# A change to a kernel

A Trainium2 kernel in raw Bass. Each change is traced through the code before it is run; then its result is given, and at the end why.

## The inputs

From the reference program:

~~~python
D_MODEL = 1024
BATCH = 1
SEQ = 512
DEPTH = 2
CHUNK = 64
N_EVEN = (DEPTH + 1) // 2
N_ODD = DEPTH // 2
EPS = 1e-6
POOL_WIDTH = D_MODEL // 2
POOL_WINDOWS = (2, 4, 8, 16)
POOL_N_GROUPS = len(POOL_WINDOWS)
POOL_GROUP = POOL_WIDTH // POOL_N_GROUPS
ATT_HEAD_DIM = 64
ATT_HEADS = (D_MODEL // 2) // ATT_HEAD_DIM
ATT_WIDTH = ATT_HEADS * ATT_HEAD_DIM
ATT_PREV_CHUNKS = 8
REL_CLIP = 256
MIX_IN = POOL_WIDTH + 3 * ATT_WIDTH
MIX_OUT = POOL_WIDTH + ATT_WIDTH
SSM_EXPAND = 2
SSM_D_INNER = SSM_EXPAND * D_MODEL
SSM_HEAD_DIM = 64
SSM_HEADS = SSM_D_INNER // SSM_HEAD_DIM
SSM_GROUPS = 8
SSM_HEADS_PER_GROUP = SSM_HEADS // SSM_GROUPS
SSM_D_STATE = 128
SSM_D_CONV = 4
SSM_CONV_DIM = SSM_D_INNER + 2 * SSM_GROUPS * SSM_D_STATE
SSM_IN = SSM_D_INNER + SSM_CONV_DIM + SSM_HEADS
DT_MIN = 0.001
DT_MAX = 0.1
MOE_GROUPS = 4
MOE_EXPERTS_PER_GROUP = 8
MOE_EXPERTS = MOE_GROUPS * MOE_EXPERTS_PER_GROUP
MOE_TOP_K = 2
MOE_D_FF = D_MODEL // 8
CTX_LEN = 256
GRID_W = 64
def setup_inputs(seed=0):
    out = dict(first_inputs(seed))
    for name, value in second_inputs(seed + 1).items():
        if name != "x":
            out[name + "_2"] = value
    return out
def setup_inputs(seed=0):
    import zlib
    import numpy as np
    out = dict(_drawn_inputs(seed))
    spreads = {}
    factors = {'rel_bias': 3.024,
     'ssm_conv_b': 3.513,
     'moe_b_group': 4.255,
     'moe_b_expert': 4.02,
     'cf_conv_b_2': 8.0,
     'cf_ln_b_2': 8.0,
     'att_sink_2': 8.0}
    for name, (base, spread) in spreads.items():
        noise = np.random.default_rng([zlib.crc32(name.encode()), seed]).standard_normal(out[name].shape)
        drawn = base * np.exp(spread * noise) if base else spread * noise
        out[name] = jnp.asarray(drawn.astype(out[name].dtype))
    for name, factor in factors.items():
        out[name] = (out[name] * factor).astype(out[name].dtype)
    return out
~~~

## The kernel

This version passes the check below. Parts that the changes do not touch are left out, as marked.

~~~python
from contextlib import ExitStack, contextmanager
import concourse.bass as bass
from concourse import mybir
F32 = mybir.dt.float32
ALU = mybir.AluOpType
ACT = mybir.ActivationFunctionType
AX = mybir.AxisListType.X
P = 128
S = 512
L = 256
D = 1024
KD = D // P
# ... lines 13 to 58 left out
class Count:
    def __init__(self, eng, key, sems, old, new):
        self.eng, self.key, self.sems, self.old, self.new = eng, key, sems, old, new
        self.n, self.local = {}, {}
        self.loop_name, self.i, self.last = None, None, None
    def landing(self, key, name):
        return self._bump(key, 16, name)
    def step(self, name=None):
        return self._bump(self.key, 1, name)
    def _bump(self, key, amount, name):
        book = self.n if self.loop_name is None else self.local
        book[key] = book.get(key, 0) + amount
        at = (key, self.loop_name, book[key])
# ... lines 72 to 74 left out
        if key == self.key:
            self.last = at
        return amount
    def _value(self, at, lag=0):
# ... lines 79 to 85 left out
    def at(self, name, lag=0):
        return self._value(self.old[name], lag) if self.old else 1
    def own(self):
        return self._value(self.last)
# ... lines 90 to 92 left out
    def loop(self, name, count):
        base = dict(self.n)
        self.local, self.last = {}, None
# ... lines 96 to 102 left out
        self.last = (self.key, None, self.n.get(self.key, 0)) if self.n.get(self.key) else None
# ... lines 104 to 134 left out
def program(nc, a, out, upto, old, new):
    ctx = ExitStack()
    with ctx:
# ... lines 138 to 147 left out
        ring = sb("ring", [P, RING, KD, P])
# ... lines 149 to 171 left out
        tensor_done, scalar_done, vector_done, gpsimd_done = (
            sems("tensor_done"), sems("scalar_done"), sems("vector_done"), sems("gpsimd_done"))
# ... lines 174 to 227 left out
        QUAD_SSM = {"B": 0, "x0": 1, "x1": 2, "z0": 3}
# ... lines 229 to 322 left out
        SSM_IN = ("B", "C", "x0", "x1", "z0", "z1")
        def ssm_col(g, n):
            return {"x0": 2048 + 256 * g, "x1": 2048 + 256 * g + P, "B": 4096 + P * g, "C": 5120 + P * g,
                    "z0": 256 * g, "z1": 256 * g + P}[n]
        def ssm_dst(g, n):
            return {"x0": g_x[:, g % 2, 0, :], "x1": g_x[:, g % 2, 1, :], "B": g_bc[:, 0, :], "C": g_bc[:, 1, :]}[n]
        def ssm_chunk(g, n):
            return {"x0": 2 * g, "x1": 2 * g + 1, "B": 16 + g, "C": 24 + g}[n]
# ... lines 331 to 370 left out
        Z_PART = {"x0": (0, S // 2), "x1": (S // 2, S // 2), "c": (S, L)}
# ... lines 372 to 378 left out
        COL = dict(ret_q=0, ret_k=512, ret_v=1024, ret_z=1536, sc_b=2048, sc_c=2560, sc_x=3072, sc_z=3584, cf_a=4096,
                   cf_g=4608, cf_z=5120, att_q=5632, att_k=6144, att_v=6272, att_z=6400, gates=6912)
        ATT_AFTER = [[("att_k", 0), ("att_v", 0)], [("att_q", 0)], [("att_q", 1)], [("att_q", 2), ("att_q", 3)]]
        def in_blocks(l):
# ... lines 383 to 385 left out
            order += [("att_z", c) for c in range(4)]
# ... lines 387 to 437 left out
        def jobname(*x):
            return ("job",) + x
# ... lines 440 to 463 left out
        def _(eng):
# ... lines 465 to 468 left out
            def job(*name):
                name = jobname(*name)
                if pe.loop_name is None:
                    b = st["j"] % BANKS
                    st["j"] += 1
                    if b in held:
                        eng.wait_ge(pe.doer(("free",) + held[b]), pe.at(("free",) + held[b]))
                else:
                    l = st["l"]
                    b = (st["j"] + l) % BANKS
                    st["l"] += 1
                    if b in st["in"]:
                        eng.wait_ge(pe.doer(("free",) + st["in"][b]), pe.at(("free",) + st["in"][b]))
                    else:
                        last = old.get(("lastjobs", pe.loop_name), {})
                        if b in last:
                            eng.wait_ge(pe.doer(("free",) + last[b]), pe.at(("free",) + last[b], lag=1))
                    st["in"][b] = name
                held[b] = name
                new[("bank", name)] = b
                return psum[:, b, :], ("full",) + name
# ... lines 490 to 496 left out
            def linear(name, rhs, nk=KD, x=True, c=False, w=None, co=S, ready=None):
                parts = ([("x", 0, S)] if x else []) + ([("c", co, L)] if c else [])
                ws = [take() for _ in range((nk + 7) // 8)] if w is None else w
                for pi, (tag, o, n) in enumerate(parts):
                    b, full = job(*name, tag)
                    for k in range(nk):
                        if ready is not None:
                            eng.wait_ge(vector_done, pe.at(("h" if tag == "x" else "hc", ready, k)))
                        mm = nc.tensor.matmul(b[:, 0:n], ws[k // 8][0][:, k % 8, :], rhs(k)[:, o:o + n],
                                              start=(k == 0), stop=(k == nk - 1))
                    names = [full]
                    if pi == len(parts) - 1:
                        names += [w_[1] for w_ in ws]
                    mm.then_inc(tensor_done, pe.step(names))
            def pair(a, b, src, ready=None):
                nb = blocks(a)
                wa, used_a = take(a)
                wb, used_b = take(b)
                def product(bank_, lhs, rhs, start, name):
                    for k in range(kd_):
                        mm = nc.tensor.matmul(flat(bank_, nb), lhs[:, k, :], rhs(k), start=(start and k == 0),
                                              stop=(k == kd_ - 1), skip_group_check=True)
                    mm.then_inc(tensor_done, pe.step(name))
                kd_ = depth(a)
                T_ = T_by if a[0] == "by" else T_sum
                low = lambda h: lambda k: halved(src[:, k, :], h, nb)
                high = lambda h: lambda k: halved(src[:, kd_ + k, :], h, nb)
                total = lambda j: lambda k: flat(T_[:, j, k, :], nb)
                s = lambda j: sum_tile(a)[:, kd_ * j:kd_ * j + kd_, :]
                x, x_full = job(*b, "0")
                if ready == "m":
# ... lines 528 to 546 stand in the diff
                eng.wait_ge(vector_done, pe.at(("S3", a)))
                if ready:
                    eng.wait_ge(vector_done, pe.at(("T3", ready, a[1])))
                product(x, wb[:, 0:kd_, :], low(1), False, ("P7", a))
                eng.wait_ge(scalar_done, pe.at(("copy_3", a)))
                eng.wait_ge(vector_done, pe.at(("S4", a)))
                product(z, s(2), high(1), False, ("P3", a))
                eng.wait_ge(vector_done, pe.at(("C22", a)))
                if ready:
                    eng.wait_ge(vector_done, pe.at(("T4", ready, a[1])))
                product(x, wb[:, kd_:2 * kd_, :], total(2), False, [x_full, used_a, used_b])
            quads = {}
            def quad_part(q, kp):
                if kp == 0:
                    quads[q] = job("quad", q)
                    eng.wait_ge(vector_done, pe.at("csilu"))
                b, full = quads[q]
                ws = [take() for _ in range(4)]
                for kk in range(2):
                    k = 2 * kp + kk
                    for j in range(4):
                        w = ws[j][0].rearrange("p k n -> p (k n)")[:, S * kk:S * kk + S]
                        mm = nc.tensor.matmul(b[32 * j:32 * j + 32, :], csilu[:, int(q >= 6), k, :], w,
                                              start=(k == 0), stop=(k == KD - 1), skip_group_check=True)
                mm.then_inc(tensor_done, pe.step([w_[1] for w_ in ws] + ([full] if kp == 3 else [])))
            def quad_turn(q):
                n = 8 if q >= 6 else 4
                eng.wait_ge(scalar_done, pe.at(("quad_rows", q)))
# ... lines 575 to 579 left out
            def norm_sum(name, src_n=KD, c=False, x=True):
# ... lines 581 to 590 left out
                for k in range(src_n):
# ... lines 592 to 600 left out
                    last = [("sq_used", name, k)]
                    if k == src_n - 1:
                        last.append(bc[1] if c else bx[1])
                    mm.then_inc(tensor_done, pe.step(last))
# ... lines 605 to 722 left out
            for c in range(16):
                if c in QUAD_INA:
                    quad_part(*QUAD_INA[c])
                linear(("inA", c), lambda k: hT[:, k, :], ready="n1_0" if c == 0 else None)
# ... lines 727 to 789 left out
            if stage_on(3):
# ... lines 791 to 834 left out
                for g in range(7):
                    ssm_scores(g)
                    for n in SSM_IN:
# ... lines 838 to 840 left out
                        if n in ("x0", "x1"):
# ... lines 842 to 888 left out
            if stage_on(6):
                eng.wait_ge(small_landed, pe.at("small"))
                for l in range(2 if upto > 6 else 1):
# ... lines 892 to 911 left out
                    for c in range(4):
# ... lines 913 to 917 left out
                        linear(("cf_g", l, c), h_, c=cx, ready=("b2", l) if c == 0 else None)
# ... lines 919 to 930 left out
                    def z_job(c, tag):
                        if tag == "x0":
# ... lines 933 to 935 left out
                        return job("att_z", l, c, tag)
# ... lines 937 to 1028 left out
                    pair(*todo[0], hT, ready="h")
# ... lines 1030 to 1054 left out
                    for i in BY_ORDER:
                        for c in (0, 2, 4, 6):
# ... lines 1057 to 1060 left out
                            pair(*todo[n + 1], br[:, 4 * i:4 * i + 4, :], ready=("by", i) if c == 0 else None)
                            n += 2
                    for j in range(4):
                        pair(*todo[50 + j], mrg, ready="m" if j == 0 else None)
# ... lines 1065 to 1077 left out
        def _(eng):
# ... lines 1079 to 1108 left out
            def moe(l):
                for e in range(EXPERTS):
                    if e >= HELD:
                        eng.wait_ge(tensor_done, sp.at(("step_done", l, (e - HELD) // 2)))
                    elif e < 2:
                        if e == 0:
                            eng.wait_ge(tensor_done, sp.at(("full",) + jobname("cT", KD - 1)) if l == 0 else sp.at(("step_done", 0, ORDER[-1])))
                    elif e == 2:
                        eng.wait_ge(tensor_done, sp.at(("full",) + jobname("out" + "AM"[l], 0, "x")))
                    elif e == 4:
                        eng.wait_ge(tensor_done, sp.at(("full",) + jobname("route", l)))
                    elif e == 5:
                        eng.wait_ge(tensor_done, sp.at(("full",) + jobname("h_tok", l, 3, 1)))
# ... lines 1122 to 1152 left out
            if stage_on(6):
                for l in range(2 if upto > 6 else 1):
                    w = a["w_in_2"][l]
                    for n, c in in_blocks(l):
                        if l == 0 and (n, c) == ("att_z", 0):
# ... lines 1158 to 1175 left out
        def _(eng):
# ... lines 1177 to 1187 left out
            def evac(job_, out_, n=S, rows=None, name=None):
                j = jobname(*job_)
                eng.wait_ge(tensor_done, ac.at(("full",) + j))
# ... lines 1191 to 1193 left out
            def tanh_half(job_, out_, n=S, name=None):
                j = jobname(*job_)
                eng.wait_ge(tensor_done, ac.at(("full",) + j))
# ... lines 1197 to 1214 left out
            def inv_root(name, div, eps, x=True, c=False):
# ... lines 1216 to 1218 left out
                for tag, o, n in parts:
                    j = jobname("ss", name, tag)
                    eng.wait_ge(tensor_done, ac.at(("full",) + j))
# ... lines 1222 to 1250 left out
            def quad_out(q):
                if q:
                    eng.wait_ge(tensor_done, ac.at(("full",) + jobname("turn", q - 1)))
# ... lines 1254 to 1270 left out
            for c in range(4):
                j = jobname("vtA", c)
                eng.wait_ge(tensor_done, ac.at(("full",) + j))
# ... lines 1274 to 1286 left out
            for h in range(8):
                for t in range(4):
                    j = jobname("ptA", h, t)
                    eng.wait_ge(tensor_done, ac.at(("full",) + j))
                    if h >= 1:
                        eng.wait_ge(tensor_done, ac.at(("full",) + jobname("oA", h - 1)))
# ... lines 1293 to 1302 left out
            def moe(l):
# ... lines 1304 to 1311 left out
                def rows_copy(i):
                    for half in range(2):
                        j = jobname("rowsT", l, i, half)
                        eng.wait_ge(tensor_done, ac.at(("full",) + j))
# ... lines 1316 to 1331 left out
            if stage_on(3):
# ... lines 1333 to 1357 left out
                def z_gate(g, zz):
                    if g >= 1:
                        eng.wait_ge(vector_done, ac.at(("yz", g - 1, zz)))
                    j = jobname("ssm", g, f"z{zz}", "x")
                    eng.wait_ge(tensor_done, ac.at(("full",) + j))
# ... lines 1363 to 1374 left out
                for g in range(8):
                    for t in range(3):
                        j = jobname("cb", g, t)
                        eng.wait_ge(tensor_done, ac.at(("full",) + j))
# ... lines 1379 to 1389 left out
                    if g < 7:
                        conv_tanh(g + 1, "x0")
# ... lines 1392 to 1400 left out
            if stage_on(4):
# ... lines 1402 to 1407 left out
                j = jobname("ss", ("b2", 0), "c")
                eng.wait_ge(tensor_done, ac.at(("full",) + j))
# ... lines 1410 to 1413 left out
            if stage_on(5):
# ... lines 1415 to 1421 left out
                j = jobname("ss", "fin1", "x")
                eng.wait_ge(vector_done, ac.at(("rstd_used", ac_prev["r"])))
                ac_prev["r"] = ("b2", 0)
                eng.wait_ge(tensor_done, ac.at(("full",) + j))
# ... lines 1426 to 1432 left out
            if stage_on(6):
# ... lines 1434 to 1441 left out
                def z_tanh_halves(z, order):
# ... lines 1443 to 1446 left out
                    for tag in order:
                        j = jobname(*z, tag)
                        eng.wait_ge(ac.doer(("full",) + j), ac.at(("full",) + j))
                        act(halved(zt(n), int(tag), nb), flat(bank(j), nb), ACT.Tanh, scale=0.5).then_inc(scalar_done, ac.step(("zt", n, tag)))
                def copies(a, b):
                    w = blocks(a) * P
                    last = before(a)
                    x, z = bank(jobname(*b, "0")), bank(jobname(*a, "1"))
                    eng.wait_ge(tensor_done, ac.at(("P1", a)))
                    if last:
                        eng.wait_ge(vector_done, ac.at(("C22", last)))
                    copy(part_sum[:, 0, 0:w], x[:, 0:w]).then_inc(scalar_done, ac.step(("copy_1", a)))
                    eng.wait_ge(tensor_done, ac.at(("P6", a)))
                    if last:
                        eng.wait_ge(vector_done, ac.at(("C12", last)))
                    copy(part_sum[:, 1, 0:w], x[:, 0:w]).then_inc(scalar_done, ac.step(("copy_2", a)))
                    eng.wait_ge(tensor_done, ac.at(("P5", a)))
                    eng.wait_ge(vector_done, ac.at(("C11", a)))
                    copy(part_sum[:, 0, 0:w], z[:, 0:w]).then_inc(scalar_done, ac.step(("copy_3", a)))
                def evac_half(b):
                    dst, name = pair_dst(b)
                    nb = blocks(("ret_k",) + b[1:]) if b[0] == "ret_v" else blocks(b)
                    j = jobname(*b, "0")
                    eng.wait_ge(tensor_done, ac.at(("full",) + j))
                    copy(halved(dst, 0, nb), flat(bank(j), nb)).then_inc(scalar_done, ac.step([("free",) + j, name + ("0",)]))
                for l in range(2 if upto > 6 else 1):
# ... lines 1473 to 1478 left out
                    for c in range(4):
# ... lines 1480 to 1484 left out
                        for tag, o, w in parts(cx, CO):
                            j = jobname("cf_g", l, c, tag)
                            eng.wait_ge(tensor_done, ac.at(("full",) + j))
# ... lines 1488 to 1506 left out
                    def z_part_out(some):
                        for c, tag in some:
                            o, w = Z_PART[tag]
                            j = jobname("att_z", l, c, tag)
                            eng.wait_ge(tensor_done, ac.at(("full",) + j))
                            act(zt(16 * l + c)[:, o:o + w], bank(j)[:, 0:w], ACT.Tanh, scale=0.5).then_inc(scalar_done, ac.step())
                            copy(br[:, c, o:o + w], bank(j)[:, 0:w]).then_inc(scalar_done, ac.step([("free",) + j, ("att_z", l, c)]))
# ... lines 1514 to 1517 left out
                    for r, (n, j) in enumerate(rounds):
# ... lines 1519 to 1521 left out
                        if r >= 1:
                            eng.wait_ge(tensor_done, ac.at(("full",) + jobname("av", l, *rounds[r - 1])))
                        else:
                            eng.wait_ge(scalar_done, ac.at(("v_tok", l, "c")))
                        for hh in range(4):
                            h = 4 * j + hh
                            for tag, kb, m in (("l", 0, nl), ("x", 3, 2)):
                                if m == 0:
                                    continue
                                jn = jobname("pt2", l, h, n, tag)
                                eng.wait_ge(tensor_done, ac.at(("full",) + jn))
                                copy(pT2[:, kb:kb + m, P * hh:P * (hh + 1)],
                                     bank(jn)[:, 0:P * m].rearrange("p (a b) -> p a b", b=P)).then_inc(scalar_done, ac.step([("free",) + jn, ("ptc2", l, n, h)]))
                        if r + 1 < len(rounds):
                            att_exp(r + 1, *rounds[r + 1])
                        jn = jobname("av", l, n, j)
                        eng.wait_ge(tensor_done, ac.at(("full",) + jn))
                        bv = bank(jn)[0:64, :].rearrange("p (a b n) -> p a b n", a=2, b=2)
                        for half in range(2):
                            copy(br[64 * half:64 * half + 64, 12 + 2 * j:14 + 2 * j, tile_at(n):tile_at(n) + P],
                                 bv[:, :, half, :]).then_inc(scalar_done, ac.step([("free",) + jn, ("att_o", l)]))
                    eng.dma_start(tabs, a["consts"][:, CONST["dplus"][0]:CONST_W - ROUTE_W]).then_inc(tabs_landed, ac.landing("tabs", ("tabs", l)))
                    zn["n"] += 4
                    def ret_tok_c(h):
                        for tag, t0, t1 in (("x", 0, 4), ("c", 4, 6)):
                            evac(("rv_tok", l, h, tag), rv_tok[:, t0:t1, :].rearrange("p a b -> p (a b)"),
                                 n=P * (t1 - t0), name=("rv_tok", l, h))
                    def ret_decay(h):
                        lf, lb = 8 * l + h, 8 * l + 4 + h
                        if h == 0:
                            eng.wait_ge(tabs_landed, ac.at(("tabs", l)))
                            eng.wait_ge(vector_done, ac.at(("att_done", l)))
                        else:
                            eng.wait_ge(vector_done, ac.at(("rctx_used", l, h - 1)))
                        for b_ in range(2):
                            act(rctx[:, b_, :], to_end, ACT.Exp, scale=col("lg", lf),
                                bias=col("lgm", lf) if b_ else col("zero")).then_inc(scalar_done, ac.step())
                            act(rtmp[:, b_, :], to_start, ACT.Exp, scale=col("lg", lb),
                                bias=col("lgp", lb) if b_ else col("zero")).then_inc(scalar_done, ac.step(("rtmp", l, h)))
                    def ret_strip(h):
# ... lines 1562 to 1570 stand in the diff
                    ret_tok_c(0)
                    for h in range(4):
                        copies(*todo[2 * h + 2])
                        if h < 3:
                            z_tanh_halves(("ret_z", l, h + 1), "10")
                        else:
                            eng.wait_ge(vector_done, ac.at(("tabs_used", l)))
                            evac_half(("sc_x", l, 0))
                        for tag, o, w in parts(cx):
                            if h >= 1:
                                eng.wait_ge(vector_done, ac.at(("rnd", l, h - 1, tag)))
                            evac(("ro", l, h, tag), ro[:, o:o + w], n=w, name=("ro_c", l, h, tag))
                        copies(*todo[2 * h + 3])
                        if h < 3:
                            ret_decay(h + 1)
                            evac_half(("ret_v", l, h + 1))
                        else:
                            z_tanh_halves(("sc_z", l, 0), "10")
                        squares(("ret", l, h), lambda k: rnd[:, 0:S], lambda k: eng.wait_ge(vector_done, ac.at(("rnd", l, h, "c" if cx else "x"))),
                                n=1, ctxs=(lambda k: rnd[:, S:S + L]) if cx else None)
                        if h < 3:
                            ret_strip(h + 1)
                            ret_tok_c(h + 1)
                        inv_root(("ret", l, h), P, col("eps"), c=cx)
                    for c in (1, 2, 3):
                        copies(*todo[8 + 2 * c])
                        eng.wait_ge(vector_done, ac.at(("sc_used", l, c - 1)))
                        evac_half(("sc_x", l, c))
                        copies(*todo[9 + 2 * c])
                        z_tanh_halves(("sc_z", l, c), "10")
                    copies(*todo[16])
# ... lines 1602 to 1606 left out
                    copies(*todo[17])
# ... lines 1608 to 1613 left out
                    copies(*todo[18])
                    z_tanh_halves(("cf_z", l, 2), "01")
                    z_tanh_halves(("cf_z", l, 3), "10")
                    def gate_tanh(m, c, i, order):
# ... lines 1618 to 1622 left out
                        for tag in order:
                            j = jobname("gate", l, c, i, tag)
# ... lines 1625 to 1627 left out
                    for i in BY_ORDER:
                        for c in (0, 2, 4, 6):
                            if n:
                                copies(*todo[18 + n])
                            gate_tanh(n, c, i, "01")
                            gate_tanh(n + 1, c + 1, i, "10")
                            copies(*todo[19 + n])
                            n += 2
                    for j in range(4):
                        copies(*todo[50 + j])
# ... lines 1638 to 1642 left out
            for t in range(4):
                for hh in range(2):
                    evac(("res", t, hh), hT_res(t)[:, hh * S:(hh + 1) * S], name=("res_c", t))
        @block.vector
        def _(eng):
            ve = Count(eng, "vector_done", sems, old, new)
            v = nc.vector
            def ts(out_, in0, s1, s2=None, op0=ALU.mult, op1=None):
                if op1 is None:
                    return v.tensor_scalar(out_, in0, s1, None, op0)
                return v.tensor_scalar(out_, in0, s1, s2, op0, op1)
            def tt(out_, in0, in1, op):
                return v.tensor_tensor(out_, in0, in1, op)
            def stt(out_, in0, s, in1, op0=ALU.mult, op1=ALU.mult):
                return v.scalar_tensor_tensor(out_, in0, s, in1, op0, op1)
            def red(out_, in_, op, negate=False):
                return v.tensor_reduce(out_, in_, AX, op, negate=negate)
            def full(*name):
                j = jobname(*name)
                eng.wait_ge(ve.doer(("full",) + j), ve.at(("full",) + j))
                return bank(j), ("free",) + j
            def landed(name):
                slot = old.get(("slot", name), 0)
                eng.wait_ge(weights_landed[slot], ve.at(("landed",) + old.get(("use", name), ("use", 0))))
                return ring[:, slot]
            def w_sums(a, b):
                wa, wb = landed(a), landed(b)
                last = before_sums(a)
                kd_, to = depth(a), sum_tile(a)
                if last:
                    eng.wait_ge(tensor_done, ve.at(("P5", last)))
                tt(to[:, 0:kd_, :], wb[:, 0:kd_, :], wb[:, kd_:2 * kd_, :], ALU.add).then_inc(vector_done, ve.step(("S1", a)))
                eng.wait_ge(vector_done, ve.own())
                tt(to[:, kd_:2 * kd_, :], to[:, 0:kd_, :], wa[:, 0:kd_, :], ALU.subtract).then_inc(vector_done, ve.step(("S2", a)))
                tt(wb[:, 0:kd_, :], wa[:, 0:kd_, :], wb[:, 0:kd_, :], ALU.subtract).then_inc(vector_done, ve.step(("S3", a)))
            def w_sum_4(a, b):
                slot = old.get(("slot", a), 0)
                last = before_sums(a)
                kd_, to = depth(a), sum_tile(a)
                if last:
                    eng.wait_ge(tensor_done, ve.at(("P3", last)))
                eng.wait_ge(vector_done, ve.at(("S2", a)))
                tt(to[:, 2 * kd_:3 * kd_, :], ring[:, slot, kd_:2 * kd_, :], to[:, kd_:2 * kd_, :], ALU.subtract).then_inc(vector_done, ve.step(("S4", a)))
            def combine(a, b, mid=None):
                nb = blocks(a)
                w = nb * P
                nxt = after(a)
                dst, name = pair_dst(a)
                ja0, ja1, jb0, jb1 = jobname(*a, "0"), jobname(*a, "1"), jobname(*b, "0"), jobname(*b, "1")
                eng.wait_ge(tensor_done, ve.at(("P2", a)))
                eng.wait_ge(scalar_done, ve.at(("copy_1", a)))
                to = flat(bank(ja0), nb) if dst is None else halved(dst, 0, nb)
                tt(to, flat(bank(ja0), nb), flat(part_sum[:, 0, :], nb), ALU.add).then_inc(vector_done, ve.step(
                    [("C11", a), ("full",) + ja0 if dst is None else ("free",) + ja0]))
                if mid:
                    mid()
                if nxt:
                    w_sums(*nxt)
                eng.wait_ge(tensor_done, ve.at(("P7", a)))
                eng.wait_ge(scalar_done, ve.at(("copy_3", a)))
                dst_b, name_b = pair_dst(b)
                to = flat(bank(jb1), nb) if dst_b is None else halved(dst_b, 1, nb)
                tt(to, flat(bank(jb0), nb), flat(part_sum[:, 0, :], nb), ALU.add).then_inc(vector_done, ve.step(
                    [("C22", a), ("full",) + jb1 if dst_b is None else name_b + ("1",)]))
                eng.wait_ge(tensor_done, ve.at(("P3", a)))
                to = flat(bank(ja1), nb) if dst is None else halved(dst, 1, nb)
                tt(to, flat(bank(ja1), nb), flat(part_sum[:, 1, :], nb), ALU.add).then_inc(vector_done, ve.step(
                    [("C12", a)] + ([("full",) + ja1] if dst is None else [("free",) + ja1, name])))
                if nxt:
                    w_sum_4(*nxt)
# ... lines 1713 to 1763 left out
            eng.wait_ge(tensor_done, ve.at(("full",) + jobname("xT", KD - 1)))
# ... lines 1765 to 1771 left out
            for g in range(4):
# ... lines 1773 to 1788 left out
                tt(other[:, 0:16], other[:, 16:32], src[:, 16:32], ALU.subtract).then_inc(vector_done, ve.step())
                stt(other[:, 32:16 + S], cur[:, 32:16 + S], 1.0 / WIN[g], src[:, 32:16 + S], ALU.mult, ALU.subtract).then_inc(vector_done, ve.step())
# ... lines 1791 to 1799 left out
            def smA(h):
                eng.wait_ge(bias_landed[h % 2], ve.at(("biasA", h)))
                for t in range(4):
                    b, free = full("scA", h, t)
                    n = P * (t + 1)
                    if h >= 2:
                        eng.wait_ge(tensor_done, ve.at(("full",) + jobname("ptA", h - 2, t)))
# ... lines 1807 to 1844 left out
            def route(l):
# ... lines 1846 to 1856 left out
                tt(r1[:, :, 0:4], G, bc(m, 4), ALU.subtract).then_inc(vector_done, ve.step())
# ... lines 1858 to 1891 left out
                tt(rs_[:, 4, :], rs_[:, 3, :], rs_[:, 2, :], ALU.subtract).then_inc(vector_done, ve.step(("top2", l)))
# ... lines 1893 to 1914 left out
                tt(e_col[0:32, 3:4], e_col[0:32, 2:3], e_col[0:32, 1:2], ALU.subtract).then_inc(vector_done, ve.step())
# ... lines 1916 to 1933 left out
                tt(in_one[:, :, :], passed[:, :, 0:STEPS], passed[:, :, 1:STEPS + 1], ALU.subtract).then_inc(vector_done, ve.step())
# ... lines 1935 to 2001 left out
            if stage_on(3):
# ... lines 2003 to 2016 left out
                def conv_tap(g, n, tap):
                    b, free = full("ssm", g, n, "x")
                    dst, chunk = ssm_dst(g, n), ssm_chunk(g, n)
                    if tap == 3:
                        if n in ("B", "C") and g >= 1:
                            eng.wait_ge(tensor_done, ve.at(("full",) + jobname("cb", g - 1, 3)))
                        if n in ("x0", "x1") and g >= 2:
# ... lines 2024 to 2035 left out
                def z_full(g, zz):
# ... lines 2037 to 2056 left out
                def arg(h, t):
# ... lines 2058 to 2061 left out
                    ts(g_seg[:, h % 4, SOFF[t]:SOFF[t] + S - t * P], acs_b[:, h % 2, t * P:S],
                       dtTok[:, t, 32 + h:33 + h], 0.0, ALU.subtract, ALU.min).then_inc(vector_done, ve.step(("arg", h)))
# ... lines 2064 to 2095 left out
                z_full(0, 0)
                z_full(0, 1)
                for g in range(8):
# ... lines 2099 to 2113 left out
                    if g < 7:
                        conv_beside(g + 1, "x0", None)
                        silu(g + 1, "x0")
# ... lines 2117 to 2125 left out
                    if g < 7:
                        for q in range(4):
                            arg(4 * g + 4, q)
                        z_full(g + 1, 0)
# ... lines 2130 to 2135 left out
                    if g < 7:
                        z_full(g + 1, 1)
# ... lines 2138 to 2168 left out
            if stage_on(6):
# ... lines 2170 to 2172 left out
                stt(col("lg", 0, 16), col("small", 0, 16), 0.0, col("lgt", 0, 16), ALU.min, ALU.subtract).then_inc(vector_done, ve.step())
# ... lines 2174 to 2193 left out
                for l in range(2 if upto > 6 else 1):
# ... lines 2195 to 2247 left out
                    def att_max(r, n, j):
# ... lines 2249 to 2251 left out
                        for hh in range(4):
                            h = 4 * j + hh
                            if r >= 2:
                                pn, pj = rounds[r - 2]
                                eng.wait_ge(tensor_done, ve.at(("full",) + jobname("pt2", l, 4 * pj + hh, pn, "x")))
# ... lines 2257 to 2265 left out
                        sink = col("small", 16 + 8 * l + 4 * j, 4)
                        tt(col("stat", 32 * q, 4), col("stat", 32 * q, 4), sink, ALU.max).then_inc(vector_done, ve.step())
                        eng.wait_ge(vector_done, ve.own())
                        ts(col("stat", 32 * q + 4, 4), col("stat", 32 * q, 4), -1.0).then_inc(vector_done, ve.step())
                        tt(col("stat", 32 * q + 12, 4), sink, col("stat", 32 * q, 4), ALU.subtract).then_inc(vector_done, ve.step(("nm2", l, n, j)))
                    def att_norm(r, n, j):
                        q = r % 2
                        w = P * len(key_tiles(n)) + L
                        eng.wait_ge(scalar_done, ve.at(("es2", l, n, j)))
                        tt(col("stat", 32 * q + 16, 4), col("stat", 32 * q + 8, 4), col("stat", 32 * q + 12, 4), ALU.add).then_inc(vector_done, ve.step())
                        eng.wait_ge(vector_done, ve.own())
                        v.reciprocal(col("stat", 32 * q + 20, 4), col("stat", 32 * q + 16, 4)).then_inc(vector_done, ve.step())
                        eng.wait_ge(vector_done, ve.own())
                        for hh in range(4):
                            pr = pr2[q][:, hh, 0:w]
                            ts(pr, pr, col("stat", 32 * q + 20 + hh)).then_inc(vector_done, ve.step(("pr2", l, n, 4 * j + hh)))
                    att_max(0, *rounds[0])
                    for r, (n, j) in enumerate(rounds):
                        att_norm(r, n, j)
                        if r + 1 < len(rounds):
                            att_max(r + 1, *rounds[r + 1])
                        taps = 3 if cx else 4
                        conv(3, taps * r, taps * r + taps)
                        if r % taps == taps - 1 if cx else r % 2:
                            c = r // 3 if cx else r // 2
                            z = zt(16 * l + c)[:, 0:S + L if cx else S]
                            eng.wait_ge(scalar_done, ve.at(("att_z", l, c)))
# ... lines 2293 to 2298 stand in the diff
                    rows_of = lambda j: T_sum[:, j].rearrange("p k (b n) -> p (k b) n", n=P)
# ... lines 2300 to 2312 stand in the diff
                    eng.wait_ge(vector_done, ve.own())
                    v.memset(col("stat", 0, 1), 0.0).then_inc(vector_done, ve.step(("att_done", l)))
                    def decay(h):
                        lf, lb = 8 * l + h, 8 * l + 4 + h
                        eng.wait_ge(tabs_landed, ve.at(("tabs", l)))
                        eng.wait_ge(vector_done, ve.own())
                        ts(dstrip, dminus, col("lg", lb)).then_inc(vector_done, ve.step())
                        eng.wait_ge(vector_done, ve.own())
                        stt(dstrip, dplus, col("lg", lf), dstrip, ALU.mult, ALU.add).then_inc(vector_done, ve.step(("darg", l, h)))
                        eng.wait_ge(scalar_done, ve.at(("rtmp", l, h)))
                        tt(rctx[:, :, :], rctx[:, :, :], rtmp[:, :, :], ALU.add).then_inc(vector_done, ve.step())
                        eng.wait_ge(scalar_done, ve.at(("dstrip", l, h)))
                        eng.wait_ge(vector_done, ve.own())
                    def ret_weights(h):
                        ks = P ** -0.5
                        for t in range(6):
                            b, free = full("rs", l, h, t)
                            dec = dstrip[:, 384 - P * t:384 - P * t + S] if t < 4 else rctx[:, t - 4, :]
                            stt(rsc[:, t, :], b, ks, dec, ALU.mult, ALU.mult).then_inc(vector_done, ve.step([free, ("rsc", l, h, t)]))
                        if cx:
                            for t in range(2):
                                b, free = full("rs_c", l, h, t)
                                stt(rsc_c[:, t, :], b[:, 0:L], ks, dstrip[:, 384 - P * t:384 - P * t + L], ALU.mult, ALU.mult).then_inc(vector_done, ve.step([free, ("rsc_c", l, h)]))
                        eng.wait_ge(vector_done, ve.own())
                        v.memset(col("stat", 1, 1), 0.0).then_inc(vector_done, ve.step([("rctx_used", l, h)] + ([("tabs_used", l)] if h == 3 else [])))
                    def ret_norm(h, zi):
                        eng.wait_ge(scalar_done, ve.at(("rstd", ("ret", l, h), "c" if cx else "x")))
                        for tag, o, w in parts(cx):
                            stt(br[:, h, o:o + w], rnd[:, o:o + w], V("ret_gn_w_2", 4 * l + h), rstd[:, o:o + w]).then_inc(vector_done, ve.step([("rstd_used", ("ret", l, h))]))
                        z_apply(zi, l, cx, h, -0.5)
                    def sc_conv(c):
                        eng.wait_ge(scalar_done, ve.at(("sc_xx", l, c, "0")))
                        eng.wait_ge(vector_done, ve.own())
                        for tag, o, w in parts(cx):
                            bo = CO if tag == "c" else 0
                            tt(sc_u[:, c % 2, 1 + bo:1 + bo + w], sc_in[:, 1, o:o + w], sc_in[:, 0, o:o + w], ALU.mult).then_inc(vector_done, ve.step(("sc_used", l, c)))
                        wv = lambda k: V("sc_conv_w_2", 12 * l + 4 * k + c)
                        y = cf_t[:, c % 2, 0:w_]
                        eng.wait_ge(vector_done, ve.own())
                        ts(y, sc_u[:, c % 2, 0:w_], wv(0)).then_inc(vector_done, ve.step())
                        for k in (1, 2):
                            eng.wait_ge(vector_done, ve.own())
                            stt(y, sc_u[:, c % 2, k:k + w_], wv(k), y, ALU.mult, ALU.add).then_inc(vector_done, ve.step())
                    def sc_out(c, n):
                        eng.wait_ge(vector_done, ve.own())
                        for tag, o, w in parts(cx):
                            bo = CO if tag == "c" else 0
                            tt(br[:, 4 + c, o:o + w], cf_t[:, c % 2, bo:bo + w], sc_in[:, 0, o:o + w], ALU.mult).then_inc(vector_done, ve.step())
                        z_apply(n, l, cx, 4 + c, 0.5)
                    def ret_center(h):
                        for tag, o, w in parts(cx):
                            b, free = full("rm", l, h, tag)
                            stt(rnd[:, o:o + w], b[:, 0:w], 1.0 / P, ro[:, o:o + w], ALU.mult, ALU.subtract).then_inc(vector_done, ve.step([free, ("rnd", l, h, tag)]))
                    def sc_z(c):
# ... lines 2367 to 2374 stand in the diff
                        if h:
                            decay(h)
                        ret_weights(h)
                        if h:
                            ret_norm(h - 1, zi[h - 1])
                        combine(*todo[2 * h + 2])
                        zi.append(z_mul("ret_z", l, h + 1, cx, h + 1, -0.5))
                        combine(*todo[2 * h + 3])
                        ret_center(h)
                    decay(3)
                    ret_weights(3)
                    ret_norm(2, zi[2])
                    combine(*todo[8])
                    v.memset(sc_u[:, :, :], 0.0).then_inc(vector_done, ve.step())
                    sc_conv(0)
                    combine(*todo[9])
                    ret_center(3)
                    n = sc_z(0)
                    ret_norm(3, zi[3])
                    sc_out(0, n)
                    for c in (1, 2, 3):
                        combine(*todo[8 + 2 * c])
                        sc_conv(c)
                        if c == 3:
                            for tag, o, w in parts(cx, CO):
                                b, free = full("lm", l, tag)
                                for k in range(4):
                                    t_ = br[:, 8 + k, o:o + w]
                                    stt(t_, b[:, 0:w], 1.0 / (4 * P), t_, ALU.mult, ALU.subtract).then_inc(vector_done, ve.step([("cf_nd", l, k)] + ([free] if k == 3 else [])))
                        combine(*todo[9 + 2 * c])
# ... lines 2405 to 2412 left out
                    combine(*todo[16])
                    z01 = [cf_z(0), cf_z(1)]
                    combine(*todo[17], mid=cf_norm)
# ... lines 2416 to 2424 left out
                    combine(*todo[18], mid=lambda: z23.extend([cf_z(2), cf_z(3)]))
# ... lines 2426 to 2434 left out
                    def merged_sums(k0, k1):
                        eng.wait_ge(vector_done, ve.own())
                        tt(part(1, k0, k1), side(4 + k0, 4 + k1, 1), part(0, k0, k1), ALU.subtract).then_inc(vector_done, ve.step(("T2", "m", l)))
                        tt(side(k0, k1, 1), side(4 + k0, 4 + k1, 1), side(k0, k1, 1), ALU.subtract).then_inc(vector_done, ve.step(("T3", "m", l)))
                        eng.wait_ge(vector_done, ve.own())
                        tt(part(2, k0, k1), side(4 + k0, 4 + k1, 0), part(1, k0, k1), ALU.subtract).then_inc(vector_done, ve.step(("T4", "m", l)))
                    def branch_sums(i):
# ... lines 2442 to 2446 left out
                        tt(to(0), at(0, 1), at(0, 0), ALU.subtract).then_inc(vector_done, ve.step())
                        eng.wait_ge(vector_done, ve.own())
                        tt(to(1), at(2, 1), to(0), ALU.subtract).then_inc(vector_done, ve.step(("T2", ("by", i), l)))
                        tt(at(0, 1), at(2, 1), at(0, 1), ALU.subtract).then_inc(vector_done, ve.step(("T3", ("by", i), l)))
                        eng.wait_ge(vector_done, ve.own())
                        tt(to(2), at(2, 0), to(1), ALU.subtract).then_inc(vector_done, ve.step(("T4", ("by", i), l)))
                    n = 0
                    w_sums(*todo[19])
                    w_sum_4(*todo[19])
                    for i in BY_ORDER:
                        branch_sums(i)
                        for c in (0, 2, 4, 6):
                            if n:
                                combine(*todo[18 + n])
                            combine(*todo[19 + n])
                            if n == 30:
                                full("gate", l, 7, i, "0")
                                tt(part(0, 0, 4), side(0, 4, 1), side(0, 4, 0), ALU.subtract).then_inc(vector_done, ve.step(("T1", "m", l)))
# ... lines 2465 to 2480 left out
                    for j in range(4):
                        combine(*todo[50 + j])
# ... lines 2483 to 2504 left out
        def _(eng):
            po = Count(eng, "gpsimd_done", sems, old, new)
            g = nc.gpsimd
            def moe(l):
# ... lines 2509 to 2516 left out
                def spare(j):
                    if j >= 2:
                        eng.wait_ge(tensor_done, po.at(("step_done", l, STATIC + j - 2)))
                    elif j:
                        eng.wait_ge(tensor_done, po.at(("full",) + jobname("h_tok", l, 3, 1)))
# ... lines 2522 to 2526 left out
                    else:
                        eng.wait_ge(tensor_done, po.at(("full",) + jobname("out" + "AM"[l], KD - 1, "x")))
# ... lines 2529 to 2643 left out
~~~

## The check

Each version is built for the chip and then run in the instruction-level simulator with its race detector on. The run must end, and the outputs must be finite and agree with the reference within bounds. A version can fail by a data race, a semaphore race, a deadlock, NaN or inf, wrong values, a read of memory that it has not written, or a refusal by the build. The simulator fills memory that was never written with NaN and refuses most reads of bytes that still belong to an earlier tile. The race detector takes semaphore waits and drains, with what follows from them, as order. Queue order serves between TensorE's matmuls and transposes, except in the row-tile case below; on another engine it does not order a compute instruction's write after an earlier compute instruction's read, whatever the distance. It also counts as data races, when nothing orders them, two engines on one PSUM bank and 32-partition quadrant, reads included; two matmuls from different row tiles of one tiling mode into one bank and quadrant; and two Pool instructions in which different Q7 cores both read or both write the same 16 partitions, the cores being counted from each operand's start partition. A wait on an engine's compute instruction covers its earlier compute instructions. Most reads of SBUF or PSUM bytes last written under another tensor's name are refused, padding included.

## Change 1, to the kernel above

~~~diff
--- before.py
+++ after.py
@@ -528,19 +528,24 @@
                     for c in range(4):
                         eng.wait_ge(vector_done, pe.at(("mrg", a[1], c)))
                 product(x, wa[:, 0:kd_, :], low(0), True, ("P1", a))
-                w, w_full = job(*a, "0")
                 if ready == "m":
+                    z, z_full = job(*a, "1")
+                    eng.wait_ge(vector_done, pe.at(("S1", a)))
+                    eng.wait_ge(vector_done, pe.at(("T1", ready, a[1])))
+                    product(z, s(0), total(0), True, ("P5", a))
                     for c in range(4, 8):
                         eng.wait_ge(vector_done, pe.at(("mrg", a[1], c)))
+                w, w_full = job(*a, "0")
                 product(w, wa[:, kd_:2 * kd_, :], high(0), True, ("P2", a))
                 eng.wait_ge(scalar_done, pe.at(("copy_1", a)))
                 eng.wait_ge(vector_done, pe.at(("S2", a)))
                 if ready:
                     eng.wait_ge(vector_done, pe.at(("T2", ready, a[1])))
                 product(x, s(1), total(1), False, ("P6", a))
-                z, z_full = job(*a, "1")
-                eng.wait_ge(vector_done, pe.at(("S1", a)))
-                product(z, s(0), total(0), True, ("P5", a))
+                if ready != "m":
+                    z, z_full = job(*a, "1")
+                    eng.wait_ge(vector_done, pe.at(("S1", a)))
+                    product(z, s(0), total(0), True, ("P5", a))
                 if pair_dst(b)[0] is None:
                     job(*b, "1")
                 eng.wait_ge(scalar_done, pe.at(("copy_2", a)))
@@ -1562,9 +1567,10 @@
                         eng.wait_ge(vector_done, ac.at(("darg", l, h)))
                         act(dstrip, dstrip, ACT.Exp).then_inc(scalar_done, ac.step(("dstrip", l, h)))
                     todo = pairs(l)
+                    eng.wait_ge(vector_done, ac.at(("att_done", l)))
+                    copies(*todo[0])
                     ret_decay(0)
                     ret_strip(0)
-                    copies(*todo[0])
                     z_tanh_halves(("ret_z", l, 0), "10")
                     copies(*todo[1])
                     evac_half(("ret_v", l, 0))
@@ -2293,6 +2299,10 @@
                             stt(z, z, 1.0, br[:, c, 0:S + L if cx else S], ALU.add, ALU.mult).then_inc(vector_done, ve.step())
                     zn["n"] += 4
                     todo = pairs(l)
+                    if l == 0:
+                        eng.wait_ge(tensor_done, ve.at(("full",) + jobname("att_z", l, 0, "x0")))
+                    w_sums(*todo[0])
+                    w_sum_4(*todo[0])
                     eng.wait_ge(tensor_done, ve.at(("full",) + jobname("pt2", l, 7, x_tiles(l)[-1], "x")))
                     lo0, lo1 = half4(hT[:, 0:4, :], 0), half4(hT[:, 0:4, :], 1)
                     hi0, hi1 = half4(hT[:, 4:8, :], 0), half4(hT[:, 4:8, :], 1)
@@ -2300,13 +2310,9 @@
                     tt(rows_of(0), lo1, lo0, ALU.subtract).then_inc(vector_done, ve.step(("T1", "h", l)))
                     eng.wait_ge(vector_done, ve.own())
                     tt(rows_of(1), hi1, rows_of(0), ALU.subtract).then_inc(vector_done, ve.step(("T2", "h", l)))
-                    if l == 0:
-                        eng.wait_ge(tensor_done, ve.at(("full",) + jobname("att_z", l, 0, "x0")))
-                    w_sums(*todo[0])
-                    w_sum_4(*todo[0])
+                    tt(lo1, hi1, lo1, ALU.subtract).then_inc(vector_done, ve.step(("T3", "h", l)))
                     eng.wait_ge(vector_done, ve.own())
                     tt(rows_of(2), hi0, rows_of(1), ALU.subtract).then_inc(vector_done, ve.step(("T4", "h", l)))
-                    tt(lo1, hi1, lo1, ALU.subtract).then_inc(vector_done, ve.step(("T3", "h", l)))
                     eng.wait_ge(scalar_done, ve.at(("att_o", l)))
                     for c in range(4):
                         z_apply(16 * l + c, l, cx, 12 + c, 0.5)
@@ -2367,8 +2373,8 @@
                         return z_mul("sc_z", l, c, cx, 4 + c, 0.5)
                     def cf_z(c):
                         return z_mul("cf_z", l, c, cx, 8 + c, 0.25)
+                    combine(*todo[0])
                     decay(0)
-                    combine(*todo[0])
                     zi = [z_mul("ret_z", l, 0, cx, 0, -0.5)]
                     combine(*todo[1])
                     for h in range(3):
~~~

### Trace

1. The diff, hunk by hunk.
   - PE `pair`: for `ready == "m"`, `job(*a, "1")` and P5 move ahead of the `mrg` 4..7 waits, of `job(*a, "0")`, and of P2 and P6. This touches two PSUM banks, `s(0)` and `total(0)`. All other pairs keep P1, P2, P6, P5.
   - ScalarE: `copies(*todo[0])` goes ahead of `ret_decay(0)`, with a new `att_done` wait. This touches `part_sum`.
   - VectorE: `w_sums`/`w_sum_4` of `todo[0]` move ahead of the last `pt2` wait, and T3 "h" moves ahead of T4.
   - VectorE: `combine(*todo[0])` moves ahead of `decay(0)`.

2. Does the early P5 have its operands? It reads `s(0)`, which S1 writes, and `total(0)`, which `("T1", "m", l)` marks. The key `("T1", ready, a[1])` matches that step. T1 is `side(0, 4, 1)` minus `side(0, 4, 0)` into `part(0, 0, 4)`, so all four k-planes exist. Both waits precede the product.

3. Do the banks survive the swap? x, w, z become x, z, w. `job` takes `st["j"] % BANKS` and waits for the `free` of the holder. The second job still precedes the `mrg` 4..7 waits, as before, and w is only requested later. `copies` and `combine` look banks up by name. P5 opens z with `start`, and each product has its own bank, so no `first_mm` clears another group here.

4. Which waits relied on P6 preceding P5? `copies` waits on P6 for copy_2 and on P5 for copy_3, each by name. `w_sums(a, b)` waits only on `("P5", last)`, then writes `to[:, 0:kd_]` (S1) and `to[:, kd_:2 * kd_]` (S2). Those planes are `s(0)`, read by P5, and `s(1)`, read by P6. In the old order a wait on P5 covered P6. For `todo[50]` it no longer does.

5. Run j = 0 by hand. PE issues P1(50), P5(50), P2(50), then waits for copy_1, S2 and T2, then issues P6(50). VectorE in `combine(*todo[50])` waits for P2(50) and copy_1(50), writes C11, then runs `w_sums(*nxt)` for `todo[51]`. If `last` is `todo[50]`, the P5 wait is already met. S1(51) runs, its own completion is awaited, and S2(51) writes planes 4 to 7 with kd_ = 4. P6(50), released by the same copy_1, reads planes 4 to 7 in four matmuls. The `landed` waits concern weights in `ring`. No printed wait joins P6(50) to S2(51).

6. Is `last` really `todo[50]`? `before_sums` and `sum_tile` are left out. With tiles alternating by pair, the predecessor would be `todo[49]` or older, and the P5 wait inside `combine` would do nothing, since the previous `combine` already waited for P3. The split of `w_sums` (P5) from `w_sum_4` (P3), with the latter placed after the P3(a) wait, fits one tile handed from a to its successor. The printed structure favours sharing.

7. Later j: `ready` is None for 51 to 53, so P5 again follows P6 there. Only the 50 to 51 handover is exposed, once per layer.

8. Scalar and vector swap around `todo[0]`: could it deadlock? ScalarE's copy_1 needs P1 and `att_done`, which VectorE steps before `combine`. C11 needs P2 and copy_1, copy_3 needs C11 and P5, and P3 needs copy_3 and S4. Only afterwards does `decay(0)` wait for `rtmp` and `dstrip`, while ScalarE reaches them after `copies`. Both queues changed alike, so no cycle forms. `part_sum` is still written after `att_done`.

9. T3 "h" writes `lo1` in place. T1 read `lo1`, and the `ve.own()` wait before T2 covers T1. T2 reads `hi1` and `rows_of(0)`, while T4 reads `hi0` after another own wait. The tensor waits that guarded T3 still come ahead of it.

10. `w_sums(*todo[0])` now precedes the `pt2` wait. If `sum_tile` shared bytes with an attention buffer, the wait on `att_z` would be the remaining guard at l = 0. The layout is left out, so this stays a lesser risk.

11. Weighing: the Trainium skill describes engines as independent processors ordered only through semaphores, so step 5 leaves an unordered write against a TensorE read, provided the sum tile is shared. The other hunks close or rest on unprinted layout. A data race on `s(1)` at the 50 to 51 handover is the expected first failure; an alternating tile would let the version pass.

Verdict before the run: it fails with a data race (chance of passing: 30 in 100).

### Result

The version failed with a data race.

~~~text
RaceCondition: Single-core race (core 0)
WRITE(ring) without proper synchronization with prior op READ(ring) which is PE instruction #5080, but this WRITE is only synchronized with PE instructions through #5079.
Prior Instruction I-7959 :  PE Matmult wait:S[vector_done]>=2206 out=[dt.float32@psum_set:[[4096, 128], [1, 384]]] in=[dt.float32@arena_set+25600:[[28672, 128], [1, 384]], dt.float32@ring_set+6656:[[8192, 128], [1, 128]]] start_tensor_calc=False stop_tensor_calc=False tile_size=(128, 128) tile_position=(0, 0) 
Current Instruction I-20998 : DVE TensorTensor wait:S[vector_done]>=2210 out=[dt.float32@ring_set+6656:[[8192, 128], [1, 512]]] in=[dt.float32@ring_set+6144:[[8192, 128], [1, 512]], dt.float32@ring_set+4096:[[8192, 128], [1, 512]]] op=AluOpType.subtract  update:S[vector_done]++1
~~~

## Trying a fix

Steps 4 and 5 found this: the write at `ring_set+6656` is S2 of `todo[51]`, the read by PE #5080 is P6 of `todo[50]`. Both offsets lie in slot 6, so `sum_tile` is shared, as step 6 favoured. S2 needs its own P6 wait.

~~~diff
--- before.py
+++ after.py
@@ -1679,4 +1679,6 @@
                     eng.wait_ge(tensor_done, ve.at(("P5", last)))
                 tt(to[:, 0:kd_, :], wb[:, 0:kd_, :], wb[:, kd_:2 * kd_, :], ALU.add).then_inc(vector_done, ve.step(("S1", a)))
+                if last:
+                    eng.wait_ge(tensor_done, ve.at(("P6", last)))
                 eng.wait_ge(vector_done, ve.own())
                 tt(to[:, kd_:2 * kd_, :], to[:, 0:kd_, :], wa[:, 0:kd_, :], ALU.subtract).then_inc(vector_done, ve.step(("S2", a)))
~~~

S2 now follows every read of `s(1)` by the previous pair, in either product order, while the P5 wait still guards S1. P6 of `todo[50]` needs copy_1, its S2 and T2, all ahead of this wait on VectorE if the left-out `merged_sums` calls precede `combine(*todo[50])`, so no cycle should form. The remaining risk is layer 1, where the early `w_sums(*todo[0])` rests on an unprinted layout. Chance of passing: 84 in 100.

The patched version passed the check.

The run confirms that the P6 wait removes the reported race and closes no cycle; it was not run on a chip. The patch cures the fault: elsewhere P5 already covers P6, and S1 may still overlap P6. It gives up only the overlap of P6 with S2 and S3, since the P7 wait that comes next in `combine` already follows P6. That the pairs are `todo[50]` and `todo[51]` fits the code, but the message does not name them. The forecast guessed where the left-out `merged_sums` calls stand. The patch also rests on the left-out `before_sums` giving `todo[50]` as `last`, which the pass bears out.

## Why change 1 failed

The rule comes from the check: semaphore waits order engines, and "A wait on an engine's compute instruction covers its earlier compute instructions." Before the change `pair` issued P6 ahead of P5, so the P5 wait in `w_sums` protected `s(1)` too.

A chip is exposed as well: the Trainium skill's architecture page calls unsynchronised access to the same memory a real hazard. Whether the outputs would show it was not run.

The trace in hindsight. Steps 4 and 5 decided it, and both hold on the point that counts: the P5 wait no longer covers P6.

Step 3 is false in "each product has its own bank": P1, P6, P7 and the last product all write x, and P5 and P3 both write z. Its conclusion holds, because P1, P2 and P5, the only products with `start`, each open a different bank.

Step 4 is false in "waits only on `("P5", last)`": `w_sums` also calls `landed(a)` and `landed(b)` and waits on `ve.own()`. None of these orders it after P6.

Step 6 rested on left-out `before_sums` and `sum_tile`. The failing run settles that the write meets P6's operand bytes. Step 10 rested on an unprinted layout; the failing run does not settle it, but the patched version keeps that move and passes the simulator.

To carry over. When instructions are reordered on one engine, such as matmul groups on TensorE, list every wait on one that moved earlier, and check whether that wait had also been protecting operands or results of those that now come after it.
